# A change to a kernel

A Trainium2 kernel in raw Bass. Each change is traced through the code before it is run; then its result is given, and at the end why.

## The inputs

From the reference program:

~~~python
D_MODEL = 1024
BATCH = 1
SEQ = 1024
DEPTH = 1
DEC_BATCH = 8
DEC_SEQ = 16
PAST_LEN = 1024
CHUNK = 64
HEAD_DIM = 64
WINDOW = 128
WIN_CHUNKS = WINDOW // CHUNK
WIN_ROWS = WIN_CHUNKS * CHUNK
BAND = (WIN_CHUNKS + 1) * CHUNK
A_HEADS = 8
A_KV_HEADS = 2
A_GROUP = A_HEADS // A_KV_HEADS
A_WIDTH = A_HEADS * HEAD_DIM
A_KV_COLS = A_KV_HEADS * HEAD_DIM
B_HEADS = 4
B_V_DIM = 2 * HEAD_DIM
B_WIDTH = B_HEADS * B_V_DIM
B_QK_COLS = B_HEADS * 2 * HEAD_DIM
MIX_WIDTH = A_WIDTH + B_WIDTH
PLE_DIM = 256
Q_BLOCK = 128
NORM_EPS = 1e-6
SUBLN_EPS = 1e-5
NEG_INF = -1e30
IN_SIZES = (A_WIDTH, A_KV_COLS, A_KV_COLS, A_WIDTH, B_QK_COLS, B_QK_COLS, B_WIDTH, B_WIDTH)
IN_COLS = sum(IN_SIZES)
SPLIT_AT = tuple(int(c) for c in np.cumsum(IN_SIZES)[:-1])
kernel_name = 'hymba_swa_sink_diffattn_alibi_streaming_step'
_drawn_inputs = setup_inputs
def setup_inputs(seed: int = 0) -> dict:
    key = jax.random.key(seed)
    ks = jax.random.split(key, 24)
    f = jnp.float32
    n = lambda k, shape, s=1.0: (jax.random.normal(k, shape, f) * s).astype(f)
    return {
        'x_prompt': n(ks[0], (BATCH, SEQ, D_MODEL)),
        'x_sample': n(ks[1], (DEC_BATCH, DEC_SEQ, D_MODEL)),
        'cache_a_k': n(ks[2], (DEPTH, DEC_BATCH, WIN_ROWS, A_KV_HEADS, HEAD_DIM)),
        'cache_a_v': n(ks[3], (DEPTH, DEC_BATCH, WIN_ROWS, A_KV_HEADS, HEAD_DIM)),
        'cache_b_k': n(ks[4], (DEPTH, DEC_BATCH, PAST_LEN, B_HEADS, 2 * HEAD_DIM)),
        'cache_b_v': n(ks[5], (DEPTH, DEC_BATCH, PAST_LEN, B_HEADS, B_V_DIM)),
        'p_prompt': n(ks[6], (DEPTH, BATCH, SEQ, PLE_DIM)),
        'p_sample': n(ks[7], (DEPTH, DEC_BATCH, DEC_SEQ, PLE_DIM)),
        'pre_norm_g': 1.0 + n(ks[8], (DEPTH, D_MODEL), 0.05),
        'post_norm_g': 1.0 + n(ks[9], (DEPTH, D_MODEL), 0.05),
        'w_in': n(ks[10], (DEPTH, D_MODEL, IN_COLS), D_MODEL ** -0.5),
        'a_sinks': n(ks[11], (DEPTH, A_HEADS), 0.5),
        'b_lambda_q1': n(ks[12], (DEPTH, HEAD_DIM), 0.1),
        'b_lambda_k1': n(ks[13], (DEPTH, HEAD_DIM), 0.1),
        'b_lambda_q2': n(ks[14], (DEPTH, HEAD_DIM), 0.1),
        'b_lambda_k2': n(ks[15], (DEPTH, HEAD_DIM), 0.1),
        'b_subln_g': 1.0 + n(ks[16], (DEPTH, B_V_DIM), 0.05),
        'w_out': n(ks[17], (DEPTH, MIX_WIDTH, D_MODEL), MIX_WIDTH ** -0.5),
        'w_gate': n(ks[18], (DEPTH, D_MODEL, D_MODEL), D_MODEL ** -0.5),
        'w_ple': n(ks[19], (DEPTH, PLE_DIM, D_MODEL), PLE_DIM ** -0.5),
        'ple_norm_g': 1.0 + n(ks[20], (DEPTH, D_MODEL), 0.05),
    }
def setup_inputs(seed=0):
    import zlib
    import numpy as np
    out = dict(_drawn_inputs(seed))
    spreads = {}
    factors = {'a_sinks': 5.123, 'b_lambda_q2': 8.0, 'ple_norm_g': 3.191}
    for name, (base, spread) in spreads.items():
        noise = np.random.default_rng([zlib.crc32(name.encode()), seed]).standard_normal(out[name].shape)
        drawn = base * np.exp(spread * noise) if base else spread * noise
        out[name] = __import__('jax').numpy.asarray(drawn.astype(out[name].dtype))
    for name, factor in factors.items():
        out[name] = (out[name] * factor).astype(out[name].dtype)
    return out
~~~

## The kernel

This version passes the check below. Parts that the changes do not touch are left out, as marked.

~~~python
from contextlib import ExitStack
import numpy as np
import concourse.bass as bass
from concourse import mybir
F32 = mybir.dt.float32
F32R = mybir.dt.float32r
ALU = mybir.AluOpType
ACT = mybir.ActivationFunctionType
AX_X = mybir.AxisListType.X
P = 128
D = 1024
KT = D // P
SEQ = 1024
NT = SEQ // P
DEC = 8
DSEQ = 16
TOK = SEQ + DEC * DSEQ
TT = TOK // P
NCH = 3
RUN = TOK // NCH
PAST = 1024
CHUNK = 64
# ... lines 23 to 25 left out
HD = 64
AG = 4
BH = 4
# ... lines 29 to 35 left out
HIGHEST = 3e38
SCALE = HD ** -0.5
NZ = 8
NKV = 5
NQ = 8
NB_IN = 2 * NKV + NQ
G_IN = NB_IN // 2
def wait(eng, sem, value):
    if not isinstance(value, int) or value > 0:
        eng.wait_ge(sem, value)
def pipeline(eng, lags, pieces, period):
    most, end = max(lags), pieces[-1][0]
    def tick(group, newest, piece=None):
        for i, lag in enumerate(lags):
# ... lines 50 to 58 left out
    for last, steps in pieces:
# ... lines 60 to 73 left out
    pipeline(eng, [lag for lag, _ in steps], [(last, [step for _, step in steps])], period)
def encoder_step(nc, xT, pT, w_in, w_out, w_gate, w_ple, gains, lam_in, sinks, tables,
# ... lines 76 to 78 left out
    with ExitStack() as whole:
        qo = whole.enter_context(nc.sbuf_tensor("qo", [P, 8, TOK], F32))
# ... lines 81 to 85 left out
        w_slot = [whole.enter_context(nc.sbuf_tensor(name, [P, KT, P], dtype))
                  for name, dtype in (("w_raw", F32), ("w_hi", F32R), ("w_lo", F32R))]
        early = whole.enter_context(nc.sbuf_tensor("strip_then_z", [P, SEQ], F32))
        with ExitStack() as attention:
            at = nc.sbuf_base
            plane = attention.enter_context(nc.sbuf_tensor("plane", [P, 2 * KT * TOK], F32))
            split = nc.alloc_sbuf_tensor_at("split", [P, 2 * KT * TOK], F32R, offset=at)
            kT = plane[:, 0:5 * TOK].rearrange("p (b t) -> p b t", b=5)
            v_tok = plane[:, 5 * TOK:10 * TOK].rearrange("p (t c) -> p t c", t=TT)
            upper = plane[:, 10 * TOK:]
            x_raw, _ = gate_operands(plane)
            x_lo, x_hi = gate_operands(split)
            diff_q = DiffQ(nc, attention, early, lam_in, tables)
# ... lines 99 to 110 left out
def gate_operands(plane):
    def tiles(first):
# ... lines 113 to 118 left out
    for newest in range(last * period + max(lag for lag, _ in steps)):
        for lag, step in steps:
# ... lines 121 to 123 left out
class Maker:
    def __init__(self, nc, ctx, phase):
        self.nc, self.ctx, self.phase = nc, ctx, phase
    def sb(self, name, shape, dtype=F32):
        return self.ctx.enter_context(self.nc.sbuf_tensor(f"{self.phase}_{name}", shape, dtype))
    def ps(self, name, shape):
        return self.ctx.enter_context(self.nc.psum_tensor(f"{self.phase}_{name}", shape, F32))
    def sem(self, name):
        return self.ctx.enter_context(self.nc.semaphore(f"{self.phase}_{name}"))
class Warm:
    def __init__(self, nc, ctx):
        self.tile = ctx.enter_context(nc.sbuf_tensor("warm", [P, P], mybir.dt.bfloat16))
        self.cleared = ctx.enter_context(nc.semaphore("warm_cleared"))
# ... lines 137 to 139 left out
        for _ in range(times):
            pe.matmul(bank.rearrange("p (n c) -> p n c", c=P), self.tile[:],
                      self.tile[:, None, :].to_broadcast([P, 512 // P, P]), start=True, stop=True)
class Rsqrt:
    STEPS = 5
    def __init__(self, mk, name, rows, cols, width, eps, places=None):
        if places is None:
            places = [mk.sb(f"{name}_{what}", [rows, cols])[:] for what in ("mean", "root", "guess", "rstd")]
        self.v, self.s, self.y, self.out = places
        self.by_dve = mk.sem(name + "_dve")
        self.by_act = mk.sem(name + "_act")
        self.width, self.eps = width, eps
    def mean(self, dve, total):
        dve.tensor_scalar(self.v, total, 1.0 / self.width, self.eps, ALU.mult, ALU.add).then_inc(self.by_dve, 1)
    def scalar(self, act, before=0):
        act.wait_ge(self.by_dve, self.STEPS * before + 1)
        act.activation(self.s, self.v, ACT.Sqrt).then_inc(self.by_act, 1)
    def invert(self, dve, before=0):
        done = self.STEPS * before
        dve.wait_ge(self.by_act, before + 1)
        dve.reciprocal(self.y, self.s).then_inc(self.by_dve, 1)
        dve.wait_ge(self.by_dve, done + 2)
        dve.scalar_tensor_tensor(out=self.s, in0=self.y, scalar=-0.5, in1=self.y,
                                 op0=ALU.mult, op1=ALU.mult).then_inc(self.by_dve, 1)
        dve.wait_ge(self.by_dve, done + 3)
        dve.tensor_tensor(self.v, self.s, self.v, ALU.mult).then_inc(self.by_dve, 1)
        dve.wait_ge(self.by_dve, done + 4)
        dve.scalar_tensor_tensor(out=self.out, in0=self.v, scalar=1.5, in1=self.y,
                                 op0=ALU.add, op1=ALU.mult).then_inc(self.by_dve, 1)
        dve.wait_ge(self.by_dve, done + 5)
    def vector(self, dve, total, before=0):
        self.mean(dve, total)
        self.invert(dve, before)
def three_passes(pe, out, w_hi, w_lo, x_hi, x_lo, start, stop):
    pe.matmul(out, w_hi, x_hi, start=start, stop=False)
    pe.matmul(out, w_hi, x_lo, start=False, stop=False)
    return pe.matmul(out, w_lo, x_hi, start=False, stop=stop)
# ... lines 177 to 182 stand in the diff
    return x.rearrange("p (n c) -> p n c", n=NCH)
def project(nc, xT, w_in, gains, tables, h_dram, vnew_dram, kT_out, vT_out,
            ka_cache, va_cache, rolled_k, rolled_v, qo, kT, v_tok, upper, consts, gain, w_slot, diff_q):
# ... lines 186 to 191 stand in the diff
        rms = upper[:, 4 * TOK:5 * TOK]
        w_raw = [w_slot[0][:], upper[:, 5 * TOK:5 * TOK + KT * P].rearrange("p (k c) -> p k c", k=KT)]
        w_hi = [w_slot[1], mk.sb("w_hi1", [P, KT, P], F32R)]
# ... lines 195 to 198 left out
        x_raw = qo
        acc = [mk.ps(f"acc{s}", [P, NCH, 512]) for s in range(2)]
# ... lines 201 to 205 left out
        w_in_sem = [mk.sem(f"w_in{s}") for s in range(2)]
        v_stored, others_stored = mk.sem("v_stored"), mk.sem("others_stored")
        x_hi_done, x_lo_done = mk.sem("x_hi_done"), mk.sem("x_lo_done")
        squared, added, first_scaled = mk.sem("squared"), mk.sem("added"), mk.sem("first_scaled")
        w_hi_done, w_lo_done = mk.sem("w_hi_done"), mk.sem("w_lo_done")
        product = mk.sem("product")
# ... lines 212 to 221 stand in the diff
            return j + 2
        warm = Warm(nc, ctx)
        block = ctx.enter_context(nc.Block())
        @block.sync
        def _(sp):
            for n in range(NCH):
                sp.dma_start(run(x_raw[:, 0, :], n), run(xT[:, 0, :], n)).then_inc(x_first[n], 16)
            for k in range(1, KT):
                if k == KT // 2:
                    sp.dma_start(w_raw[1], w_in[NZ + 1]).then_inc(w_in_sem[1], 16)
                sp.dma_start(x_raw[:, k, :], xT[:, k, :]).then_inc(x_in[k], 16)
            sp.dma_start(consts[:], tables["consts"]).then_inc(consts_in, 16)
            diff_q.load(sp)
# ... lines 235 to 241 stand in the diff
                    sp.dma_start(h_dram[k], x_raw[:, k, :]).then_inc(h_stored, 16)
            sp.dma_start(rolled_k, ka_cache[:, :, DSEQ:WIN]).then_inc(others_stored, 16)
            sp.dma_start(rolled_v, va_cache[:, DSEQ:WIN, :]).then_inc(others_stored, 16)
            sp.wait_ge(v_copied, NKV * 3)
            sp.dma_start(vnew_dram, v_tok[:, TT - 1, :]).then_inc(others_stored, 16)
            sp.wait_ge(others_stored, 16 * (NKV + 3))
            sp.wait_ge(v_stored, 16 * NKV)
            sp.wait_ge(h_stored, 16 * KT)
        @block.scalar
        def _(act):
            def high(j):
                act.wait_ge(w_in_sem[j % 2], 16 * (j // 2 + 1))
                wait(act, product, j - 1)
                act.activation(w_hi[j % 2][:], w_raw[j % 2], ACT.Copy).then_inc(w_hi_done, 1)
# ... lines 256 to 258 left out
            def x_high(k):
                act.wait_ge(x_in[k], 16)
                act.activation(x_hi[:, k, :], x_raw[:, k, :], ACT.Copy,
                               scale=g_pre[:, k:k + 1]).then_inc(x_hi_done, 1)
# ... lines 263 to 273 left out
            for n in range(NCH):
                act.wait_ge(x_first[n], 16)
                act.activation(run(x_hi[:, 0, :], n), run(x_raw[:, 0, :], n), ACT.Copy,
                               scale=g_pre[:, 0:1]).then_inc(x_hi_done, 1)
# ... lines 278 to 290 left out
            for j in range(2, NB_IN):
# ... lines 292 to 295 left out
                if j == 3:
                    act.wait_ge(first_scaled, 1)
                    act.dma_start(kT_out[0], kT[:, 0, :]).then_inc(others_stored, 16)
# ... lines 299 to 302 left out
                if 2 <= j - 2 < 2 * NKV:
                    g, r = divmod(j - 2, 2)
                    if r == 0:
                        act.wait_ge(evacuated, j - 1)
                        act.dma_start(kT_out[g], kT[:, g, :]).then_inc(others_stored, 16)
                    else:
# ... lines 309 to 314 stand in the diff
            for j in range(2, NB_IN):
                pool.wait_ge(w_hi_done, splits(j))
                pool.wait_ge(product, j - 1)
                pool.tensor_tensor(w_lo[j % 2][:], w_raw[j % 2], w_hi[j % 2][:].bitcast(F32),
                                   ALU.subtract).then_inc(w_lo_done, 1)
            pool.wait_ge(w_lo_done, splits(NB_IN - 1))
        @block.tensor
        def _(pe):
# ... lines 323 to 352 left out
            def spread_squares():
                pe.wait_ge(added, KT)
                pe.wait_ge(consts_in, 16)
                for n in range(NCH):
# ... lines 357 to 363 stand in the diff
                    return
                pe.wait_ge(w_lo_done, splits(2 * g + r))
                pe.wait_ge(evacuated, 2 * g + r - 1)
                for k in range(KT):
                    if isinstance(g, int) and g == 1 and r == 0:
                        if k == NORM_AT:
                            spread_squares()
                    if isinstance(g, int) and g == 1:
# ... lines 372 to 374 left out
                            turn(0, 1)
                        elif r == 1 and k == FIRST_TURN_AT + 1:
# ... lines 377 to 386 stand in the diff
                wait(pe, v_copied, 3 * g + (0, -1, 1)[j])
                for t in range(n):
# ... lines 389 to 391 left out
            def turn_v(g, r):
                if r == 0 or isinstance(g, int) and g == 0:
                    return
                pe.wait_ge(evacuated, 2 * g + 2)
                for j in range(2):
# ... lines 397 to 403 stand in the diff
                dve.wait_ge(w_hi_done, done)
                dve.tensor_tensor(w_lo[r][:, rows, :], w_raw[r][:, rows, :], w_hi[r][:, rows, :].bitcast(F32),
                                  ALU.subtract).then_inc(w_lo_done, 1)
            def x_low(part, k, done):
                dve.wait_ge(x_hi_done, done)
                dve.scalar_tensor_tensor(out=part(x_lo[:, k, :]), in0=part(x_raw[:, k, :]), scalar=g_pre[:, k:k + 1],
                                         in1=part(x_hi[:, k, :]).bitcast(F32), op0=ALU.mult,
# ... lines 411 to 448 left out
            dve.tensor_tensor(kT[:, 0, :], kT[:, 0, :], rms, ALU.mult).then_inc(first_scaled, 1)
            dve.tensor_tensor(tmp[1], first_v, rms, ALU.mult).then_inc(first_scaled, 1)
            for j in range(2, 2 * NKV):
# ... lines 452 to 455 left out
                if r == 0:
                    to = kT[:, g, :]
                else:
                    wait(dve, v_turned, 3 * g)
                    wait(dve, v_stored, 16 * g)
                    to = tmp[1]
                dve.tensor_tensor(by_runs(to), acc_runs(r), by_runs(rms), ALU.mult).then_inc(evacuated, 1)
                k = j - 2
                dve.wait_ge(added, KT)
# ... lines 465 to 471 stand in the diff
                                         in1=by_runs(rms), op0=ALU.mult, op1=ALU.mult).then_inc(evacuated, 1)
            dve.wait_ge(evacuated, NB_IN)
class Band:
    def __init__(self, nc, ctx, sinks, tables):
        mk = Maker(nc, ctx, "band")
        self.band = mk.sb("table", [P, AG, BAND])
        self.sink_of = mk.sb("sink_of", [P, 2, AG + 1])
        self.arrived = mk.sem("arrived")
        self.sinks, self.tables = sinks, tables
    def load(self, sp):
        for m in range(2):
            for odd in range(2):
                rows, source = slice(odd * CHUNK, (odd + 1) * CHUNK), slice(m * CHUNK, (m + 1) * CHUNK)
                sp.dma_start(self.band[rows, 2 * m:2 * m + 2, :],
                             self.tables["band"][source, odd:AG:2, :]).then_inc(self.arrived, 16)
                sp.dma_start(self.sink_of[rows, m, :], self.sinks[source, :]).then_inc(self.arrived, 16)
class Ahead:
    UNITS = 5
    PER_ITEM = 4
    def __init__(self, nc, ctx, x_raw, neg_lam, sinks, tables, kb_cache, vb_cache,
                 ka_cache, va_cache, vnew_dram, h_dram, w_in, w_slot):
        mk = Maker(nc, ctx, "ahead")
        self.ring = mk.sb("ring", [P, self.UNITS * BH * 512])
# ... lines 495 to 508 left out
        self.neg_lam, self.tables, self.sinks = neg_lam, tables, sinks
        self.caches = kb_cache, ka_cache, vb_cache, va_cache, vnew_dram
        self.x_raw, self.h_dram, self.w_in, self.w_slot = x_raw, h_dram, w_in, w_slot
# ... lines 512 to 520 left out
    def load_unit(self, sp, u):
        item, part = divmod(u, self.PER_ITEM)
# ... lines 523 to 556 left out
def neg_lambda(mk, lam_in):
# ... lines 558 to 563 left out
    def vector(dve):
        dve.wait_ge(arrived, 16)
        dve.tensor_tensor(vec[:, 0:4:2, :], vec[:, 0:4:2, :], vec[:, 1:4:2, :], ALU.mult).then_inc(by_dve, 1)
# ... lines 567 to 569 left out
        dve.tensor_scalar(exps[:, 0:1], exps[:, 0:1], LAMBDA_INIT, None, ALU.add).then_inc(by_dve, 1)
# ... lines 571 to 573 left out
    def scalar(act):
        act.wait_ge(by_dve, 2)
        act.activation(exps[:], dots[:], ACT.Exp).then_inc(by_act, 1)
    return out, load, vector, scalar
class DiffQ:
    def __init__(self, nc, ctx, strip, lam_in, tables):
        mk = Maker(nc, ctx, "diff_q")
# ... lines 581 to 589 stand in the diff
        self.slot_b = [mk.sb(f"slot_b{p}", [P, P]) for p in range(2)]
        self.slot_a = [mk.sb(f"slot_a{p}", [P, P]) for p in range(2)]
        self.zeroed, self.ready, self.qo = mk.sem("zeroed"), mk.sem("ready"), qo
# ... lines 593 to 597 left out
    def place(self, pool, item, r):
        tokens = slice(SEQ + item * DSEQ, SEQ + (item + 1) * DSEQ)
        for m in range(2):
            rows = slice(m * HD, (m + 1) * HD)
            pool.tensor_copy(self.slot_b[r][rows, :].rearrange("p (h m t) -> p h m t", h=BH, m=2)[:, :, m],
                             self.qo[rows, BH:2 * BH, tokens]).then_inc(self.ready, 1)
            pool.tensor_copy(self.slot_a[r][rows, m * HD:(m + 1) * HD].rearrange("p (g t) -> p g t", g=AG),
                             self.qo[rows, 0:AG, tokens]).then_inc(self.ready, 1)
# ... lines 606 to 651 stand in the diff
        block = ctx.enter_context(nc.Block())
        @block.sync
        def _(sp):
# ... lines 655 to 658 left out
        def _(pool):
            ahead.zero_own(pool)
            ahead.keep_new_keys(pool, kT)
            ahead.split_first(pool)
# ... lines 663 to 675 stand in the diff
                    count = banks_before[i] + b
                    wait(pe, block_out, count - 1)
                    for j in range(n):
                        k = 4 * b + j
                        last = pe.transpose(blocks[:, count % 2, j * P:(j + 1) * P],
                                            prob[i % 4][:, 0, k * P:(k + 1) * P], ident)
                    last.then_inc(block_ready, 1)
            def average(i, h, t):
                pe.wait_ge(block_out, banks_before[i + 1])
                wait(pe, o_done, i - 1)
# ... lines 686 to 688 left out
                last.then_inc(av_done, 1)
            sequence([(0, scores), (3, turn), (4, average)])
        @block.vector
        def _(dve):
# ... lines 693 to 736 stand in the diff
                wait(act, av_done, i - 1)
                for b, n in banks(t):
                    count = banks_before[i] + b
                    act.wait_ge(block_ready, count + 1)
                    act.activation(turned[i % 2][:, 4 * b:4 * b + n, :],
# ... lines 742 to 757 stand in the diff
                               scale=inv[i % 8][:, 0:1]).then_inc(o_done, 1)
            sequence([(3, clear), (4, take), (0, exponent)])
            act.wait_ge(o_done, LAST)
# ... lines 761 to 766 stand in the diff
        nsink = mk.sb("nsink", [P, AG])
        slot = [spare[:, HALF * p:HALF * (p + 1)] for p in range(2)]
# ... lines 769 to 778 stand in the diff
        waited = mk.sb("waited", [P, 1])
        squares, other = (spare[:, 2 * HALF + 4 * P * i:2 * HALF + 4 * P * (i + 1)].rearrange("p (i c) -> p i c", c=P)
                           for i in range(2))
        normed = [other, squares]
        ssq = mk.sb("ssq", [P, BH * NT])
        sub = Rsqrt(mk, "sub", P, BH * NT, P, SUB_EPS)
        gain_sub = mk.sb("gain_sub", [P, 1])
        score = mk.ps("score", [P, 2, 512])
# ... lines 787 to 789 left out
        padded, nsink_done, scored = mk.sem("padded"), mk.sem("nsink_done"), mk.sem("scored")
        biased, max_ready, over_done = mk.sem("biased"), mk.sem("max_ready"), mk.sem("over_done")
        exp_done, den_done, inv_done = mk.sem("exp_done"), mk.sem("den_done"), mk.sem("inv_done")
        q_ready, scaled = mk.sem("q_ready"), mk.sem("scaled")
        block_ready, out_act, out_dve = mk.sem("block_ready"), mk.sem("out_act"), mk.sem("out_dve")
        av_done, o_out = mk.sem("av_done"), mk.sem("o_out")
# ... lines 796 to 805 left out
        def _(sp):
# ... lines 807 to 815 left out
        def _(pool):
# ... lines 817 to 825 left out
            def scale(g, r):
# ... lines 827 to 829 left out
                part = prob[item % 4][:, :, col:col + n]
# ... lines 831 to 839 left out
        def _(pe):
            def scores(g, r):
                item = 2 * g + r
                _, n = seen(g, r)
                first = (item + 1) * CHUNK - n
                pe.wait_ge(q_ready, item + 1)
                wait(pe, biased, AG * item)
                for j in range(2):
                    for m in range(2):
                        rows = slice(m * HD, (m + 1) * HD)
                        last = pe.matmul(score[:, m, j * 256:j * 256 + n],
                                         slot[r][rows, j * P:(j + 1) * P],
                                         kT[rows, 0, first:first + n], start=True, stop=True)
                last.then_inc(scored, 1)
# ... lines 854 to 862 left out
            def average(g, r):
# ... lines 864 to 867 left out
                for b in halves(g):
                    for m in range(2):
                        rows = slice(m * HD, (m + 1) * HD)
# ... lines 871 to 885 left out
        def _(dve):
            dve.wait_ge(band.arrived, 128)
            dve.wait_ge(padded, 4)
            for odd in range(2):
                rows = slice(odd * CHUNK, (odd + 1) * CHUNK)
# ... lines 891 to 894 left out
            def bias(g, r):
                item = 2 * g + r
                col, n = seen(g, r)
                dve.wait_ge(scored, item + 1)
                wait(dve, block_ready, item - 3)
                dve.memset(waited[:], 0.0)
                for s in range(AG):
                    dve.tensor_tensor_reduce(prob[item % 4][:, s, col:col + n],
                                             score[:, s // 2, (s % 2) * 256:(s % 2) * 256 + n],
                                             bias_tab[:, s, BAND - n:BAND], 1.0, HIGHEST, ALU.add, ALU.min,
                                             top[item % 4][:, s:s + 1]).then_inc(biased, 1)
                dve.wait_ge(biased, AG * (item + 1))
                dve.tensor_tensor(nmax[item % 4][:], top[item % 4][:], nsink[:], ALU.min).then_inc(max_ready, 1)
                dve.wait_ge(max_ready, item + 1)
                dve.tensor_tensor(over[item % 4][:], nmax[item % 4][:], nsink[:], ALU.subtract).then_inc(over_done, 1)
# ... lines 910 to 945 left out
            def exponent(g, r):
                item = 2 * g + r
                col, n = seen(g, r)
                act.wait_ge(over_done, item + 1)
                for s in range(AG):
                    act.activation(prob[item % 4][:, s, col:col + n], prob[item % 4][:, s, col:col + n], ACT.Exp, scale=-1.0,
                                   bias=nmax[item % 4][:, s:s + 1], accum_out=norm[item % 4][:, s:s + 1]).then_inc(exp_done, 1)
                act.activation(sink_e[item % 4][:], over[item % 4][:], ACT.Exp).then_inc(exp_done, 1)
# ... lines 954 to 988 left out
def gates_and_sample(nc, ahead, sample_q, x_raw, x_hi, x_lo, w_in, w_out, w_slot, z_sample, qo, ident):
    ROW = 2 * DSEQ
# ... lines 991 to 996 left out
        mk = Maker(nc, ctx, "smp")
        ka, va, own, new_keys = ahead.ka, ahead.va, ahead.own, ahead.new_keys
        w_raw = w_slot[0]
# ... lines 1000 to 1006 left out
        prob = mk.sb("prob", [P, PAST + 2 * P])
        turned = mk.sb("turned", [P, NB_KEYS + 2, P])
        waited = mk.sb("waited", [P, 1])
        o_b, o_a = mk.sb("o_b", [P, P]), mk.sb("o_a", [P, P])
        top, nmax, over = mk.sb("top", [P, 1]), mk.sb("nmax", [P, 2]), mk.sb("over", [P, 1])
        norm = mk.sb("norm", [P, 3])
        den = mk.sb("den", [P, 2])
        inv = [mk.sb(f"inv{p}", [P, 2]) for p in range(2)]
        coef = [mk.sb(f"coef{p}", [P, 1]) for p in range(2)]
        score = mk.ps("score", [P, 3, 512])
        blocks = mk.ps("blocks", [P, 2, 512])
        mixed = mk.ps("mixed", [P, 512])
        acc = mk.ps("acc", [P, 2, 512])
# ... lines 1020 to 1026 left out
        scored = mk.sem("scored")
        biased, max_ready, over_done = mk.sem("biased"), mk.sem("max_ready"), mk.sem("over_done")
        exp_done, den_done, inv_done = mk.sem("exp_done"), mk.sem("den_done"), mk.sem("inv_done")
        coef_done, block_ready = mk.sem("coef_done"), mk.sem("block_ready")
        out_act, out_dve = mk.sem("out_act"), mk.sem("out_dve")
        av_done, o_done, posted = mk.sem("av_done"), mk.sem("o_done"), mk.sem("posted")
# ... lines 1033 to 1104 left out
            def scores(i):
                r = i % 2
                own_tokens = slice(i * DSEQ, (i + 1) * DSEQ)
                pe.wait_ge(q_ready, PLACES * (i + 1))
                wait(pe, biased, 2 * i)
                for c in range(2):
                    ahead.wait_unit(pe, ahead.PER_ITEM * i + c)
                    keys = ahead.unit(ahead.PER_ITEM * i + c)
                    for h in range(BH):
                        rows = slice(h * ROW, (h + 1) * ROW)
                        last = pe.matmul(score[rows, c, :], slot_b[r][:, rows], keys[:, h, :], start=True, stop=True)
                    last.then_inc(k_used, 1)
                if i == 0:
                    pe.wait_ge(ahead.kept, 3)
                for h in range(BH):
                    rows = slice(h * ROW, (h + 1) * ROW)
                    pe.matmul(score[rows, 2, 0:DSEQ], slot_b[r][:, rows], new_keys[:, h + 1, own_tokens],
                              start=True, stop=True)
                pe.matmul(score_a[:, 0:DSEQ], slot_a[r][:], new_keys[:, 0, own_tokens], start=True, stop=True)
                pe.wait_ge(ahead.small_in[r], 64 * (i // 2 + 1))
                pe.matmul(score_a[:, DSEQ:DSEQ + WIN], slot_a[r][:], ka[r][:],
                          start=True, stop=True).then_inc(scored, 1)
# ... lines 1127 to 1191 left out
            def multiply(u):
                dve.wait_ge(sigmoid, u + 1)
                dve.tensor_tensor(swish[u % 2][:], acc[:, u % 2, 0:RUN], swish[u % 2][:], ALU.mult).then_inc(multiplied, 1)
            def bias(i):
                dve.wait_ge(scored, i + 1)
                wait(dve, exp_done, 3 * i)
                wait(dve, block_ready, 3 * i)
                dve.memset(waited[:], 0.0)
                dve.tensor_tensor_reduce(prob[:, 0:PAST + DSEQ], score_b, ahead.bias_b[:], 1.0, HIGHEST,
                                         ALU.add, ALU.min, nmax[:, 0:1]).then_inc(biased, 1)
                dve.tensor_tensor_reduce(prob[:, FIRST_A:PAST + 2 * P], score_a, ahead.bias_a[:], 1.0, HIGHEST,
                                         ALU.add, ALU.min, top[:]).then_inc(biased, 1)
                dve.wait_ge(biased, 2 * (i + 1))
                dve.tensor_tensor(nmax[:, 1:2], top[:], nsink[:], ALU.min).then_inc(max_ready, 1)
                dve.wait_ge(max_ready, i + 1)
                dve.tensor_tensor(over[:], nmax[:, 1:2], nsink[:], ALU.subtract).then_inc(over_done, 1)
# ... lines 1208 to 1265 left out
            def exponent(i):
                act.wait_ge(over_done, i + 1)
                wait(act, den_done, 2 * i)
                act.activation(prob[:, 0:PAST + DSEQ], prob[:, 0:PAST + DSEQ], ACT.Exp, scale=-1.0,
                               bias=nmax[:, 0:1], accum_out=norm[:, 0:1]).then_inc(exp_done, 1)
                act.activation(prob[:, FIRST_A:PAST + 2 * P], prob[:, FIRST_A:PAST + 2 * P], ACT.Exp,
                               scale=-1.0, bias=nmax[:, 1:2], accum_out=norm[:, 1:2]).then_inc(exp_done, 1)
                act.activation(norm[:, 2:3], over[:], ACT.Exp).then_inc(exp_done, 1)
# ... lines 1274 to 1308 left out
def merge(nc, w_slot, z_sample, xT, pT, w_out, w_gate, w_ple, yT, qo, ident, ones, g_sub, g_post, g_ple):
    NB = 8
    PLE0, GATE0, END = NB, 2 * NB, 3 * NB
    with ExitStack() as ctx:
        mk = Maker(nc, ctx, "mrg")
        a_hi, a_lo = mk.sb("a_hi", [P, KT, TOK], F32R), mk.sb("a_lo", [P, KT, TOK], F32R)
        mix = mk.sb("mix", [P, KT, TOK])
        x = qo
        p_emb = mk.sb("p_emb", [P, PKT, TOK])
        w_raw, w_hi, w_lo = weight_slots(mk, w_slot)
# ... lines 1319 to 1327 left out
        acc = [mk.ps(f"acc{s}", [P, NCH, 512]) for s in range(2)]
        small = mk.ps("small", [P, 2, 512])
        w_in = [mk.sem(f"w_in{s}") for s in range(2)]
# ... lines 1331 to 1340 left out
        normed, h_done = mk.sem("normed"), mk.sem("h_done")
# ... lines 1342 to 1479 left out
            def multiply(j, parts=(), between={}):
                if j > 0:
                    pe.wait_ge(w_lo_done, split_count(j))
                free_banks(j)
                for k in range(KT):
                    if k in between:
                        between[k]()
                    for s in parts:
                        pe.wait_ge(s, k + 1)
                    for n in range(NCH):
                        last = three_passes(pe, acc[j % 2][:, n, 0:RUN], w_hi[j % 2][:, k, :], w_lo[j % 2][:, k, :],
                                            run(a_hi[:, k, :], n), run(a_lo[:, k, :], n),
                                            start=(k == 0), stop=(k == KT - 1))
                last.then_inc(product, 1)
# ... lines 1494 to 1651 left out
    strip = _slopes(BH)[0] * dist
# ... lines 1653 to 1679 left out
    order = np.concatenate([a_z + window, b_z + np.arange(512)] + [c for kv in zip(ks, vs) for c in kv]
                           + [a_q + window, b_q + np.arange(512)])
# ... lines 1682 to 1690 left out
        w_in=_blocks(f["w_in"][0], order),
# ... lines 1692 to 1723 left out
~~~

## The check

Each version is built for the chip and then run in the instruction-level simulator with its race detector on. The run must end, and the outputs must be finite and agree with the reference within bounds. A version can fail by a data race, a semaphore race, a deadlock, NaN or inf, wrong values, a read of memory that it has not written, or a refusal by the build. The simulator fills memory that was never written with NaN and refuses most reads of bytes that still belong to an earlier tile.

## Change 1, to the kernel above

~~~diff
--- before.py
+++ after.py
@@ -177,6 +177,8 @@
 def weight_slots(mk, w_slot):
     own = [mk.sb(name, [P, KT, P], dtype) for name, dtype in (("w_raw1", F32), ("w_hi1", F32R), ("w_lo1", F32R))]
     return tuple([lasting, new] for lasting, new in zip(w_slot, own))
+def block_of(j):
+    return j if j < 2 * NKV else 2 * NKV + (j - 2 * NKV + BH) % NQ
 def run(x, n):
     return x[:, n * RUN:(n + 1) * RUN]
 def by_runs(x):
@@ -186,6 +188,7 @@
     ident, ones, g_pre = consts[:, 0:P], consts[:, P:2 * P], gain[:, 0:8]
     with ExitStack() as ctx:
         mk = Maker(nc, ctx, "in")
+        arena = nc.alloc_sbuf_tensor_at("opening", [P, 8 * SEQ], F32, offset=nc.sbuf_base)
         x_hi, x_lo = mk.sb("x_hi", [P, KT, TOK], F32R), mk.sb("x_lo", [P, KT, TOK], F32R)
         squares = [upper[:, s * TOK:(s + 1) * TOK] for s in range(2)]
         tmp = [upper[:, s * TOK:(s + 1) * TOK] for s in range(2, 4)]
@@ -212,10 +215,12 @@
         evacuated = mk.sem("evacuated")
         spread, mean_done, root_done, rms_done = mk.sem("spread"), mk.sem("mean"), mk.sem("root"), mk.sem("rms_done")
         v_turned, v_copied = mk.sem("v_turned"), mk.sem("v_copied")
-        h_done, h_stored = mk.sem("h_done"), mk.sem("h_stored")
+        h_done, h_stored, freed = mk.sem("h_done"), mk.sem("h_stored"), mk.sem("freed")
+        heads = DiffHeads(diff_q, arena, [acc[0][:, 0, :], acc[0][:, 2, :]], [diff_q.strip], qo, kT)
         first_v = kT[:, 4, :]
         HEAD = 2
         NORM_AT, LAST_TURN_AT, FIRST_TURN_AT = 1, 1, 4
+        OPEN_AT = (2, 3, 5)
         def acc_runs(r):
             return acc[r][:, :, 0:RUN]
         def splits(j):
@@ -235,7 +240,7 @@
             for j in range(2, NB_IN):
                 r = j % 2
                 sp.wait_ge(w_lo_done, splits(j - 2))
-                sp.dma_start(w_raw[r], w_in[NZ + j]).then_inc(w_in_sem[r], 16)
+                sp.dma_start(w_raw[r], w_in[NZ + block_of(j)]).then_inc(w_in_sem[r], 16)
                 k = j - 5
                 if 0 <= k < KT:
                     sp.wait_ge(h_done, k + 1)
@@ -309,6 +314,8 @@
                         copy_v(g)
                         act.wait_ge(evacuated, j - 1)
                         act.dma_start(vT_out[g], tmp[1]).then_inc(v_stored, 16)
+            for i in range(diff_q.OPENED):
+                heads.exponent(act, i)
         @block.gpsimd
         def _(pool):
             pool.wait_ge(w_lo_done, splits(1))
@@ -357,7 +364,7 @@
                     if n == 2:
                         pe.wait_ge(mean_done, 1)
                     pe.matmul(small[:, n % 2, 0:RUN], ones, run(total, n), start=True, stop=True).then_inc(spread, 1)
-            def multiply(g, r, turns_last=lambda g: not isinstance(g, int) or 2 <= g <= NKV):
+            def multiply(g, r, turns_last=lambda g: not isinstance(g, int) or 2 <= g <= NKV, amid=None):
                 if isinstance(g, int) and g == 0:
                     if r == 0:
                         first_blocks()
@@ -377,10 +384,14 @@
                             turn(0, 2)
                     elif r == 1 and k == LAST_TURN_AT and turns_last(g):
                         turn(g - 1, 2)
+                    if amid:
+                        amid(k)
                     for n in range(NCH):
                         last = three_passes(pe, acc[r][:, n, 0:RUN], w_hi[r][:, k, :], w_lo[r][:, k, :],
                                             run(x_hi[:, k, :], n), run(x_lo[:, k, :], n),
                                             start=(k == 0), stop=(k == KT - 1))
+                    if amid and k < KT - 1:
+                        last.then_inc(freed, 1)
                 last.then_inc(product, 1)
             def turn(g, j):
                 t0, n = ((0, 4), (4, 4), (8, 1))[j]
@@ -397,7 +408,15 @@
                     turn(g, j)
             def multiply_q(g, r):
                 multiply(g, r, turns_last=lambda g: isinstance(g, int) and g == NKV)
-            pipeline(pe, (0, 1), [(NKV, (multiply, turn_v)), (G_IN, (multiply_q, None))], 2)
+            def open_heads(k):
+                if k == OPEN_AT[0]:
+                    pe.wait_ge(evacuated, NB_IN - 1)
+                if k in OPEN_AT:
+                    heads.scores(pe, OPEN_AT.index(k))
+            def multiply_last(g, r):
+                multiply(g, r, turns_last=lambda g: False, amid=open_heads if r == 1 else None)
+            pipeline(pe, (0, 1), [(NKV, (multiply, turn_v)), (G_IN - 1, (multiply_q, None)),
+                                  (G_IN, (multiply_last, None))], 2)
         @block.vector
         def _(dve):
             def low(r, rows, done):
@@ -465,7 +484,14 @@
                 dve.scalar_tensor_tensor(out=x_raw[:, k, :], in0=x_raw[:, k, :], scalar=g_pre[:, k:k + 1],
                                          in1=rms, op0=ALU.mult, op1=ALU.mult).then_inc(h_done, 1)
             for j in range(2 * NKV, NB_IN):
-                k = j - 2 * NKV
+                k = block_of(j) - 2 * NKV
+                if j == NB_IN - 1:
+                    dve.wait_ge(diff_q.strip_in, 16)
+                    for i in range(diff_q.OPENED):
+                        dve.wait_ge(freed, -(-(2 * SEQ * i + SEQ + 512) // TOK))
+                        heads.bias(dve, i)
+                        if i > 0:
+                            heads.weigh(dve, i - 1)
                 dve.wait_ge(product, j + 1)
                 dve.wait_ge(h_stored, 16 * KT)
                 dve.scalar_tensor_tensor(out=by_runs(qo[:, k, :]), in0=acc_runs(j % 2), scalar=-SCALE,
@@ -581,9 +607,105 @@
         self.strip, self.strip_in = strip, mk.sem("strip_in")
         self.tables = tables
         self.neg_lam, self.load_lambda, self.lambda_vector, self.lambda_scalar = neg_lambda(mk, lam_in)
+        mk = Maker(nc, ctx, "diff")
+        self.nmax = [mk.sb(f"nmax{p}", [P, 2]) for p in range(2)]
+        self.norm = [mk.sb(f"norm{p}", [P, 2]) for p in range(2)]
+        self.part = [[mk.sb(f"part{i}{p}", [P, 2]) for p in range(2)] for i in range(2)]
+        self.inv = [mk.sb(f"inv{p}", [P, 2]) for p in range(8)]
+        self.coef = mk.sb("coef", [P, 1])
+        self.waited = mk.sb("waited", [P, 4])
+        self.scored, self.biased = mk.sem("scored"), mk.sem("biased")
+        self.exp_done, self.inv_done = mk.sem("exp_done"), mk.sem("inv_done")
+        self.coef_done, self.weighted = mk.sem("coef_done"), mk.sem("weighted")
+        self.topped, self.block_ready = mk.sem("topped"), mk.sem("block_ready")
+        self.stripped = mk.sem("stripped")
+        self.order = [(0, 3), (0, 2), (0, 1), (0, 7), (1, 0), (0, 6), (1, 1), (0, 5),
+                      (1, 2), (0, 4), (1, 3), (0, 0), (1, 7), (1, 4), (1, 6), (1, 5)]
+        for t in range(NT):
+            self.order += [(2, t), (3, NT - 1 - t)]
+        self.banks_before = [0]
+        for _, t in self.order:
+            self.banks_before.append(self.banks_before[-1] + 1 + (t >= 4))
+    OPENED = 3
     def load(self, sp):
         self.load_lambda(sp)
         sp.dma_start(self.strip[:], self.tables["strip"]).then_inc(self.strip_in, 16)
+    def pieces(self, i):
+        n = (self.order[i][1] + 1) * P
+        return [(c, min(512, n - c)) for c in range(0, n, 512)]
+    def biased_through(self, i, c):
+        return 2 * (self.banks_before[i] + c + 1)
+    def last_reader(self, i, c):
+        earlier = [e for e in range(i) if len(self.pieces(e)) > c]
+        return self.biased_through(earlier[-1], c) if earlier else 0
+    def topped_through(self, i):
+        return sum(t >= 4 for _, t in self.order[:i + 1])
+class DiffHeads:
+    def __init__(self, tiles, arena, score, strips, qo, kT):
+        self.tiles, self.score, self.strips, self.qo, self.kT = tiles, score, strips, qo, kT
+        self.prob = [arena[:, 2 * SEQ * p:2 * SEQ * (p + 1)].rearrange("p (m k) -> p m k", m=2) for p in range(4)]
+    def scores(self, pe, i):
+        tiles = self.tiles
+        h, t = tiles.order[i]
+        for piece, (c, n) in enumerate(tiles.pieces(i)):
+            wait(pe, tiles.biased, tiles.last_reader(i, piece))
+            for m in range(2):
+                rows = slice(m * HD, (m + 1) * HD)
+                last = pe.matmul(self.score[m][:, c:c + n], self.qo[rows, BH + h, t * P:(t + 1) * P],
+                                 self.kT[rows, h + 1, c:c + n], start=True, stop=True)
+            last.then_inc(tiles.scored, 1)
+    def bias(self, dve, i):
+        tiles = self.tiles
+        h, t = tiles.order[i]
+        strip = self.strips[h % 2]
+        n = (t + 1) * P
+        if i >= 4:
+            dve.wait_ge(tiles.block_ready, tiles.banks_before[i - 3])
+        for piece, (c, size) in enumerate(tiles.pieces(i)):
+            dve.wait_ge(tiles.scored, tiles.banks_before[i] + piece + 1)
+            dve.memset(tiles.waited[:, 2 * (i % 2) + piece:2 * (i % 2) + piece + 1], 0.0)
+            for m in range(2):
+                least = (tiles.nmax if t < 4 else tiles.part[piece])[i % 2]
+                dve.tensor_tensor_reduce(self.prob[i % 4][:, m, c:c + size], self.score[m][:, c:c + size],
+                                         strip[:, SEQ - n + c:SEQ - n + c + size],
+                                         1.0, HIGHEST, ALU.add, ALU.min,
+                                         least[:, m:m + 1]).then_inc(tiles.biased, 1)
+    def top(self, dve, i):
+        tiles = self.tiles
+        if tiles.order[i][1] >= 4:
+            dve.wait_ge(tiles.biased, tiles.biased_through(i, 1))
+            dve.tensor_tensor(tiles.nmax[i % 2][:], tiles.part[0][i % 2][:], tiles.part[1][i % 2][:],
+                              ALU.min).then_inc(tiles.topped, 1)
+    def invert(self, dve, i):
+        tiles = self.tiles
+        dve.wait_ge(tiles.exp_done, 2 * i + 2)
+        dve.reciprocal(tiles.inv[i % 8][:], tiles.norm[i % 2][:]).then_inc(tiles.inv_done, 1)
+    def mix(self, dve, i):
+        tiles = self.tiles
+        dve.wait_ge(tiles.inv_done, i + 1)
+        dve.scalar_tensor_tensor(out=tiles.coef[:], in0=tiles.inv[i % 8][:, 1:2], scalar=tiles.neg_lam[:, 0:1],
+                                 in1=tiles.norm[i % 2][:, 0:1], op0=ALU.mult, op1=ALU.mult).then_inc(tiles.coef_done, 1)
+        dve.wait_ge(tiles.coef_done, i + 1)
+        n = (tiles.order[i][1] + 1) * P
+        dve.scalar_tensor_tensor(out=self.prob[i % 4][:, 0, 0:n], in0=self.prob[i % 4][:, 1, 0:n],
+                                 scalar=tiles.coef[:, 0:1], in1=self.prob[i % 4][:, 0, 0:n],
+                                 op0=ALU.mult, op1=ALU.add).then_inc(tiles.weighted, 1)
+    def weigh(self, dve, i):
+        self.invert(dve, i)
+        self.mix(dve, i)
+    def exponent(self, act, i):
+        tiles = self.tiles
+        t = tiles.order[i][1]
+        wait(act, tiles.coef_done, i - 1)
+        n = (t + 1) * P
+        if t < 4:
+            act.wait_ge(tiles.biased, tiles.biased_through(i, 0))
+        else:
+            act.wait_ge(tiles.topped, tiles.topped_through(i))
+        for m in range(2):
+            act.activation(self.prob[i % 4][:, m, 0:n], self.prob[i % 4][:, m, 0:n], ACT.Exp,
+                           scale=-1.0, bias=tiles.nmax[i % 2][:, m:m + 1],
+                           accum_out=tiles.norm[i % 2][:, m:m + 1]).then_inc(tiles.exp_done, 1)
 class SampleQ:
     def __init__(self, nc, ctx, qo):
         mk = Maker(nc, ctx, "sample_q")
@@ -606,46 +728,22 @@
 def diff_prompt(nc, ahead, band, diff_q, o, qo, kT, v_tok, ident):
     with ExitStack() as ctx:
         mk = Maker(nc, ctx, "diff")
-        arena = ahead.ring
-        prob = [arena[:, 2 * SEQ * p:2 * SEQ * (p + 1)].rearrange("p (m k) -> p m k", m=2) for p in range(4)]
         turned = [mk.sb(f"turned{p}", [P, NT, P]) for p in range(2)]
-        nmax = [mk.sb(f"nmax{p}", [P, 2]) for p in range(2)]
-        norm = [mk.sb(f"norm{p}", [P, 2]) for p in range(2)]
-        part = [[mk.sb(f"part{i}{p}", [P, 2]) for p in range(2)] for i in range(2)]
-        inv = [mk.sb(f"inv{p}", [P, 2]) for p in range(8)]
-        coef = mk.sb("coef", [P, 1])
-        waited = mk.sb("waited", [P, 4])
-        neg_lam = ahead.neg_lam
         strips = [diff_q.strip, mk.sb("strip1", [P, SEQ])]
         score = [mk.ps(f"score{m}", [P, SEQ]) for m in range(2)]
         blocks = mk.ps("blocks", [P, 2, 512])
         mixed = [mk.ps(f"mixed{p}", [P, 512]) for p in range(2)]
-        scored, biased = mk.sem("scored"), mk.sem("biased")
-        exp_done, inv_done = mk.sem("exp_done"), mk.sem("inv_done")
-        coef_done, weighted, topped = mk.sem("coef_done"), mk.sem("weighted"), mk.sem("topped")
-        block_ready, block_out = mk.sem("block_ready"), mk.sem("block_out")
-        av_done, o_done, stripped = mk.sem("av_done"), mk.sem("o_done"), mk.sem("stripped")
-        order = []
-        for h in range(0, BH, 2):
-            for t in range(NT):
-                order += [(h, NT - 1 - t), (h + 1, t)] if h == 0 else [(h, t), (h + 1, NT - 1 - t)]
+        heads = DiffHeads(diff_q, ahead.ring, score, strips, qo, kT)
+        prob, inv = heads.prob, diff_q.inv
+        biased, weighted, block_ready = diff_q.biased, diff_q.weighted, diff_q.block_ready
+        stripped, block_out = diff_q.stripped, mk.sem("block_out")
+        av_done, o_done = mk.sem("av_done"), mk.sem("o_done")
+        order, banks_before = diff_q.order, diff_q.banks_before
         LAST = len(order)
-        banks_before = [0]
-        for _, t in order:
-            banks_before.append(banks_before[-1] + 1 + (t >= 4))
         def banks(t):
             return [(b, min(4, t + 1 - 4 * b)) for b in range(1 + (t >= 4))]
-        def pieces(t):
-            return [(c, min(512, (t + 1) * P - c)) for c in range(0, (t + 1) * P, 512)]
-        def biased_through(i, c):
-            return 2 * (banks_before[i] + c + 1)
-        def last_reader(i, c):
-            earlier = [e for e in range(i) if len(pieces(order[e][1])) > c]
-            return biased_through(earlier[-1], c) if earlier else 0
-        def topped_through(i):
-            return sum(t >= 4 for _, t in order[:i + 1])
         def sequence(steps):
-            for newest in range(LAST + max(lag for lag, _ in steps)):
+            for newest in range(diff_q.OPENED, LAST + max(lag for lag, _ in steps)):
                 for lag, step in steps:
                     if 0 <= newest - lag < LAST:
                         step(newest - lag, *order[newest - lag])
@@ -663,13 +761,7 @@
         @block.tensor
         def _(pe):
             def scores(i, h, t):
-                for piece, (c, n) in enumerate(pieces(t)):
-                    wait(pe, biased, last_reader(i, piece))
-                    for m in range(2):
-                        rows = slice(m * HD, (m + 1) * HD)
-                        last = pe.matmul(score[m][:, c:c + n], qo[rows, BH + h, t * P:(t + 1) * P],
-                                         kT[rows, h + 1, c:c + n], start=True, stop=True)
-                    last.then_inc(scored, 1)
+                heads.scores(pe, i)
             def turn(i, h, t):
                 pe.wait_ge(weighted, i + 1)
                 for b, n in banks(t):
@@ -693,44 +785,20 @@
             dve.wait_ge(diff_q.strip_in, 16)
             dve.tensor_scalar(strips[1][:], strips[0][:], 0.25, None, ALU.mult).then_inc(stripped, 1)
             def bias(i, h, t):
-                strip = strips[h % 2]
                 if i == LAST // 2:
-                    dve.wait_ge(biased, biased_through(i - 1, len(pieces(order[i - 1][1])) - 1))
+                    dve.wait_ge(biased, diff_q.biased_through(i - 1, len(diff_q.pieces(i - 1)) - 1))
                     dve.wait_ge(stripped, 1)
                     for old in strips:
                         dve.tensor_scalar(old[:], old[:], 0.0625, None, ALU.mult).then_inc(stripped, 1)
                 dve.wait_ge(stripped, 3 if i >= LAST // 2 else 1)
-                n = (t + 1) * P
-                if i >= 4:
-                    dve.wait_ge(block_ready, banks_before[i - 3])
-                for piece, (c, size) in enumerate(pieces(t)):
-                    dve.wait_ge(scored, banks_before[i] + piece + 1)
-                    dve.memset(waited[:, 2 * (i % 2) + piece:2 * (i % 2) + piece + 1], 0.0)
-                    for m in range(2):
-                        least = (nmax if t < 4 else part[piece])[i % 2]
-                        dve.tensor_tensor_reduce(prob[i % 4][:, m, c:c + size], score[m][:, c:c + size],
-                                                 strip[:, SEQ - n + c:SEQ - n + c + size],
-                                                 1.0, HIGHEST, ALU.add, ALU.min,
-                                                 least[:, m:m + 1]).then_inc(biased, 1)
+                heads.bias(dve, i)
             def top(i, h, t):
-                if t >= 4:
-                    dve.wait_ge(biased, biased_through(i, 1))
-                    dve.tensor_tensor(nmax[i % 2][:], part[0][i % 2][:], part[1][i % 2][:],
-                                      ALU.min).then_inc(topped, 1)
+                heads.top(dve, i)
             def invert(i, h, t):
-                dve.wait_ge(exp_done, 2 * i + 2)
-                dve.reciprocal(inv[i % 8][:], norm[i % 2][:]).then_inc(inv_done, 1)
-            def factor(i, h, t):
-                dve.wait_ge(inv_done, i + 1)
-                dve.scalar_tensor_tensor(out=coef[:], in0=inv[i % 8][:, 1:2], scalar=neg_lam[:, 0:1],
-                                         in1=norm[i % 2][:, 0:1], op0=ALU.mult, op1=ALU.mult).then_inc(coef_done, 1)
-            def weigh(i, h, t):
-                dve.wait_ge(coef_done, i + 1)
-                n = (t + 1) * P
-                dve.scalar_tensor_tensor(out=prob[i % 4][:, 0, 0:n], in0=prob[i % 4][:, 1, 0:n],
-                                         scalar=coef[:, 0:1], in1=prob[i % 4][:, 0, 0:n],
-                                         op0=ALU.mult, op1=ALU.add).then_inc(weighted, 1)
-            sequence([(0, bias), (1, invert), (0, top), (1, factor), (1, weigh)])
+                heads.invert(dve, i)
+            def mix(i, h, t):
+                heads.mix(dve, i)
+            sequence([(0, bias), (1, invert), (0, top), (1, mix)])
         @block.scalar
         def _(act):
             def clear(i, h, t):
@@ -742,16 +810,7 @@
                                    blocks[:, count % 2, 0:n * P].rearrange("p (k c) -> p k c", k=n),
                                    ACT.Copy).then_inc(block_out, 1)
             def exponent(i, h, t):
-                wait(act, coef_done, i - 1)
-                n = (t + 1) * P
-                if t < 4:
-                    act.wait_ge(biased, biased_through(i, 0))
-                else:
-                    act.wait_ge(topped, topped_through(i))
-                for m in range(2):
-                    act.activation(prob[i % 4][:, m, 0:n], prob[i % 4][:, m, 0:n], ACT.Exp,
-                                   scale=-1.0, bias=nmax[i % 2][:, m:m + 1],
-                                   accum_out=norm[i % 2][:, m:m + 1]).then_inc(exp_done, 1)
+                heads.exponent(act, i)
             def take(i, h, t):
                 act.wait_ge(av_done, i + 1)
                 act.activation(o[:, 8 * h + t, :], mixed[i % 2][:, 0:P], ACT.Copy,
@@ -761,6 +820,7 @@
 def window_prompt(nc, ahead, band, sample_q, diff_o, spare, qo, kT, v_tok, ident, g_sub):
     NORM = NCHUNK // 4
     HALF = 2 * P
+    SMALL = 3 * HALF + 14 * P
     with ExitStack() as ctx:
         mk = Maker(nc, ctx, "win")
         bias_tab = band.band
@@ -769,10 +829,8 @@
         prob = [mk.sb(f"prob{p}", [P, AG, 2 * P]) for p in range(4)]
         turned = [mk.sb("turned0", [P, 2, AG * P])[:],
                   spare[:, 3 * HALF + 6 * P:3 * HALF + 14 * P].rearrange("p (b c) -> p b c", b=2)]
-        top = [mk.sb(f"top{p}", [P, AG]) for p in range(4)]
-        nmax = [mk.sb(f"nmax{p}", [P, AG]) for p in range(4)]
-        over = [mk.sb(f"over{p}", [P, AG]) for p in range(4)]
-        sink_e = [mk.sb(f"sink_e{p}", [P, AG]) for p in range(4)]
+        top, nmax, over, sink_e = ([spare[:, SMALL + AG * (4 * i + p):SMALL + AG * (4 * i + p + 1)] for p in range(4)]
+                                   for i in range(4))
         norm = [mk.sb(f"norm{p}", [P, AG]) for p in range(4)]
         den = [mk.sb(f"den{p}", [P, AG]) for p in range(4)]
         inv = [mk.sb(f"inv{p}", [P, AG]) for p in range(4)]
~~~

### Trace

1. Hunks in diff order.
- `block_of`: j below 10 unchanged; j = 10..17 maps to 14, 15, 16, 17, 10, 11, 12, 13.
- `project` start: `arena` "opening", [P, 8192] F32, placed at `nc.sbuf_base` just before `x_hi` and `x_lo`.
- Semaphore `freed`; `heads` over acc[0] banks 0 and 2; `OPEN_AT = (2, 3, 5)`.
- SP: weight block index goes through `block_of`.
- ACT: `exponent` for items 0, 1, 2 after its loop.
- PE: `amid` callback, `freed` increments, `multiply_last`.
- DVE: `k = block_of(j) - 10`; at j = 17, bias for items 0..2 and weigh for 0, 1.
- `DiffQ`: small tiles, semaphores, `order` and `banks_before` move here. `DiffHeads` holds the steps.
- `diff_prompt`: uses `DiffHeads` on `ahead.ring`; `sequence` begins at `OPENED`; `factor` and `weigh` merge into `mix`.
- `window_prompt`: `top, nmax, over, sink_e` move to `spare` from element 2560 to 2624.

2. Does the block permutation match on both sides? SP loads `w_in[NZ + block_of(j)]` and DVE writes `qo[:, block_of(j) - 10, :]`. For j = 10 the weight is block 14 and the target is qo 4; j = 13 gives 17 and 7; j = 14 gives 10 and 0; j = 17 gives 13 and 3. The host order puts `a_q` first and `b_q` second, so qo 4..7 still hold the diff heads. The weights follow the data; this closes.

3. Are the operands of the early scores ready? At k = 2 of j = 17 PE runs `pe.wait_ge(evacuated, NB_IN - 1)`, which is 17. That is j = 16 evacuated, so acc[0] is free and qo 4 (j = 10) and kT 1 (j = 2) are written. Items 0..2 are all h = 0, so only qo 4 and kT 1 are read. DVE's j = 17 write goes to qo 3. DVE evacuates j = 16 before entering the new block, so the wait can be met.

4. PSUM. acc[0] takes banks 0..2 and acc[1] banks 3..5 if allocation is in code order. The early scores write into one 512-column bank per m, in banks 0 and 2. The K = 64 matmuls use different row tiles but different banks, so the row-tile collision that the Trainium skill describes under PSUM does not arise. The open accumulation in acc[1] lies in other banks, so `start=True` on the scores clears none of its written-bits.

5. Can a write to the arena hit live `x_hi`? "opening" and `x_hi` start at the same base if the placed allocation leaves the base alone; that builder code is not printed, and the verdict does not rest on it. Tile k of `x_hi` covers elements 1152k to 1152k + 1151. Item i ends at most at 2048i + 1024 + 512. The `freed` wait gives ceil(1536/1152) = 2, ceil(3584/1152) = 4, ceil(5632/1152) = 5. After k, `freed` is k + 1, so the waits mean k = 1, 3 and 4 done, while the items reach tiles 1, 3 and 4. The arena's 32768 bytes stay inside `x_hi`'s 36864, so `x_lo` is untouched. The tensor-engine page of the Trainium skill says matmuls complete in program order, so one increment on the last matmul covers the earlier ones and the earlier blocks.

6. Deadlock in the opening.
- k = 2: scores(0), `scored` 1. Its `biased` wait is zero.
- DVE: `freed` 2, `scored` 1, bias(0), `biased` 2.
- k = 3: scores(1) waits `biased` 2; met.
- DVE: `freed` 4 comes after the k = 3 products; bias(1), `biased` 4; weigh(0) waits `exp_done` 2.
- ACT: its loop ends with work needing `product` 16 at most in the printed lines; exponent(0) waits `biased` 2.
- k = 5: scores(2) waits `biased` 4, and does not need weigh(0).
- DVE: `freed` 5, `scored` 3, bias(2); weigh(1) waits `exp_done` 4.
- ACT: exponent(2) waits `coef_done` 1, met by weigh(0).

`freed` gets 7 increments and product comes at k = 7, so every wait has a source.

7. Small tiles. bias(2) rewrites nmax[0], which exponent(0) reads: weigh(0) already waited `exp_done` 2. exponent(2) rewrites norm[0]: `coef_done` 1 shows the mix of item 0 has read it. In `mix`, `coef` is read after `coef_done` i + 1 and `inv` after `inv_done` i + 1, so the same-engine reads have waits. The reduce outputs are read by ACT after `biased`.

8. `neg_lam` is now read inside `project`. `diff_q.load(sp)` runs there, but the lines that call `lambda_vector` and the vector's last lines are left out. Whether its final write is waited upon cannot be told, so nothing is charged to it. The strip is covered by `dve.wait_ge(diff_q.strip_in, 16)`.

9. Handover to `diff_prompt`. At newest = 3 PE does scores(3) and turn(0); DVE does bias(3), invert(2), top(3), mix(2); ACT does clear(0) and exponent(3). Items 0..2 had scores, bias and exponent, and 0, 1 had weigh, so each step runs exactly once per item. scores(3) waits `last_reader(3, 0)` = 6, met by bias(2); piece 1 has no earlier reader. Its `scored` values are 4 and 5, against `banks_before[3]` = 3. exponent(3) waits `coef_done` 2 and `topped` 1. The semaphores live in `attention`, so their counts carry over.

10. Unfinished ACT work at the block's end: exponent(2) has no ACT wait after it. Its users are invert(2) with `exp_done` 6 and then mix(2); top(3) writes nmax[1], not nmax[0]. bias(4), which writes nmax[0], comes after invert(2). The open tail is covered.

11. PSUM handover: `score` takes banks 0, 1 and 2, 3, so score[0] piece 0 is bank 0 and score[1] piece 0 is bank 2, the same banks as the early ones. `biased` 6 guards them. Bank 3 was acc[1], read by the evacuation before `dve.wait_ge(evacuated, NB_IN)`.

12. Items 0..2 in the arena are later read through `ahead.ring`. This needs ring's address to equal the base at `project`'s entry. `ring` is the first tile of `Ahead`, and `project`'s own tiles are released before; the lines that place `Ahead` and `Band` are left out. Prob offsets 2048p are the same in both, and 8192 fits ring's 10240.

13. New order. The first 16 items hold (0, 0..7) and (1, 0..7), each once; the second 16 hold heads 2 and 3. The strip rescale at i = 16 still falls between head pairs. A middle trip, i = 8, item (1, 2): bias waits `block_ready` `banks_before[5]`, given by turn(4), which PE issues at newest 7 before scores(8). prob reuse is four deep. At the end, newest 35 runs turn(32), skipped, and average(31); `o_done` 32 is reached. inv[i % 8] is rewritten only after average(i + 3) waited for an `o_done` beyond item i.

14. Window tiles. The old last use of `spare` ends at 3·256 + 14·128 = 2560 and the new tiles take 2560..2623, four columns each, with no overlap among them. If `spare` is upper (6912) less 32·128 for the diff output, 2816 elements remain; that size is not printed. Each column is written before it is read. Space grows by 148 bytes of small tiles in `project` before padding, and the window gives 256 back; the total cannot be formed.

15. Weighing: no printed line gives a fault. The riskiest new access is DVE writing prob over live `x_hi`, closed by `dve.wait_ge(freed, -(-(2 * SEQ * i + SEQ + 512) // TOK))`. What remains open is the ring's address, the `neg_lam` completion and the size of `spare`. The forecast is a pass.

Verdict before the run: it passes the check (chance of passing: 75 in 100).

### Result

The version was refused by the build.

~~~text
AssertionError: SBUF tensor opening_50 offset=146320 not aligned to 32
  line 1768, in kernel: encoder_step(nc, tables=table_args, **args)
  line 99, in encoder_step: project(nc, xT, w_in, gains, tables, h_dram, vnew_dram, kT_out, vT_out,
  line 191, in project: arena = nc.alloc_sbuf_tensor_at("opening", [P, 8 * SEQ], F32, offset=nc.sbuf_base)
~~~

## Trying a fix

The build refuses `opening_50` because its start, 146320, is 32 · 4572 + 16. The line added at 191 hands `nc.sbuf_base` to a placed allocation. The last SBUF tile before it is `waited` in `DiffQ`, also added: [P, 4] F32, 16 bytes per partition; only semaphores and lists follow. An end 16 bytes past a multiple of 32 fits tiles that are aligned where they start, though the allocator's code is not printed. A repair must supply an aligned base that is also the start of `x_hi` and, likely, of `Ahead`'s `ring`. Widening `waited` to eight columns moves the base to 146336 = 32 · 4573, for placed and ordinary tiles alike. Rounding only the offset would trust the allocator to round equally. The other placed tensor, `split`, comes earlier and was not refused.

~~~diff
--- before.py
+++ after.py
@@ -614,5 +614,5 @@
         self.inv = [mk.sb(f"inv{p}", [P, 2]) for p in range(8)]
         self.coef = mk.sb("coef", [P, 1])
-        self.waited = mk.sb("waited", [P, 4])
+        self.waited = mk.sb("waited", [P, 8])
         self.scored, self.biased = mk.sem("scored"), mk.sem("biased")
         self.exp_done, self.inv_done = mk.sem("exp_done"), mk.sem("inv_done")
~~~

The base becomes 146336, so the alignment assertion holds, and `x_hi` can start on the same byte. The extra columns are never addressed; no count or wait changes. Space grows by at most 16 bytes per partition, likely none if `x_hi` was rounded up to 146336 anyway. What remains is what the refusal hid: the total space, the left-out place of `ring`, the completion of `neg_lam` and the size of `spare`. A pass is likelier than not. Chance of passing: 74 in 100.

The patched version read memory that it had not written, or went out of bounds.

~~~text
RuntimeError: Attempt to read data for sbuf tensor ahead_ring (id: 43) accessed memory that's potentially conflicting with
  - opening_50 (line 191, 
~~~

### A second try, on top of the first

The first fault is gone: `opening_50` is accepted by the build, and another fault that the refusal hid now shows. The message is cut after its first entry. In `project`, `heads.bias` and `heads.exponent` write items 0 to 2 through the handle `opening`. `diff_prompt` builds its `DiffHeads` on `ahead.ring`, so turn(0) and mix(2) would read those bytes through a tensor that did not write them. The simulator counts them as still belonging to the earlier tensor, even where both addresses agree. The line with `DiffHeads(diff_q, ahead.ring, ...)` sets it off. The repair can carry the same handle over. `diff_q` is passed to both functions, so it can hold it without touching left-out calls; `ring` likely keeps the bytes reserved. The other tiles carried over, such as `nmax` and `inv`, already keep one handle in `DiffQ`.

~~~diff
--- before.py
+++ after.py
@@ -189,5 +189,5 @@
     with ExitStack() as ctx:
         mk = Maker(nc, ctx, "in")
-        arena = nc.alloc_sbuf_tensor_at("opening", [P, 8 * SEQ], F32, offset=nc.sbuf_base)
+        arena = diff_q.arena = nc.alloc_sbuf_tensor_at("opening", [P, 8 * SEQ], F32, offset=nc.sbuf_base)
         x_hi, x_lo = mk.sb("x_hi", [P, KT, TOK], F32R), mk.sb("x_lo", [P, KT, TOK], F32R)
         squares = [upper[:, s * TOK:(s + 1) * TOK] for s in range(2)]
@@ -734,5 +734,5 @@
         blocks = mk.ps("blocks", [P, 2, 512])
         mixed = [mk.ps(f"mixed{p}", [P, 512]) for p in range(2)]
-        heads = DiffHeads(diff_q, ahead.ring, score, strips, qo, kT)
+        heads = DiffHeads(diff_q, diff_q.arena, score, strips, qo, kT)
         prob, inv = heads.prob, diff_q.inv
         biased, weighted, block_ready = diff_q.biased, diff_q.weighted, diff_q.block_ready
~~~

Every read and write of `prob` in both blocks now names `opening`, so no byte changes owner at the handover. No wait, count or space total moves. The ring's own units must be loaded through `ring` before they are read, which takes the bytes back. The risk is `ring` not starting at 146336, so that another tile overlaps the arena, or a load into units 0 to 3 that the left-out lines order loosely. A pass is likelier than not. Chance of passing: 77 in 100.

The patched version passed the check.

The run confirms both repairs in the simulator: the aligned base and one handle for `prob`. No version was run on a chip. The first patch cures the build fault; neither patch adds a wait. The first try asked too much where it said that the aligned base must also be the start of `x_hi`: item 2 ends by element 5632 of the arena and the five freed tiles hold 5760, so a start a few bytes into `x_hi` would also have kept the items inside the freed tiles. That `ring` "likely keeps the bytes reserved" was a guess at left-out lines, and whether `ring` starts where `opening` does stays unshown. The alignment depends on where the last tile before the placement ends: a tile added after `waited` whose size is not a multiple of 32 bytes per partition could spoil it.

## Why change 1 failed

A tensor placed by hand with only its `offset` given, as here, must start at a multiple of 32; the rule comes from the build's assertion. The passing kernel uses the same form for `split`, with `at = nc.sbuf_base`. What comes directly before it is `early`, 1024 · 4 = 4096 bytes per partition, a size that likely kept that base aligned.

The second rule is the simulator's: it refuses most reads, through another tensor over the same bytes, of data written through one placed tensor while the bytes still belong to the first. Before the change, `prob` was a view of `ahead.ring` throughout `diff_prompt`, so the items were written and read through one tensor. The change moved the first writes into `project`, before the handover. If both tensors start on the same byte, naming `diff_q.arena` leaves the addresses as they were; if they do not, it also makes the reads find the data. In the first case the second patch only quiets the simulator's check, and the program does the same as before it. The runs do not tell which case holds, because the lines that place `Ahead` are left out.

On a chip. The build refuses this version, so no program exists and nothing reaches a chip.

The trace in hindsight. No step tested the offset's alignment. Step 5 came nearest: "Tile k of `x_hi` covers elements 1152k to 1152k + 1151" takes the view and `x_hi` to share a start. It left open only whether placement moves the base, not whether the base is aligned.

Step 14 summed the new tiles to 148 bytes and spoke of padding. It did not ask what end they leave for the `offset=nc.sbuf_base` that follows. Comparing `waited`, `[P, 4]`, with the 4096-byte `early` before `split` would have raised the question.

Step 12 came nearest to the second fault. It saw that the items are later read through `ahead.ring`, but asked only whether the addresses agree, not whether the simulator lets another tensor read the bytes. The check's own text says that it refuses most reads of bytes that still belong to an earlier tile. Whether the addresses differ was not shown. For reading these items the patched version does not need them to agree, because it hands `diff_q.arena` to `diff_prompt`. Step 15 then said "no printed line gives a fault", which is false: the placement at `nc.sbuf_base` and the `DiffHeads` built on `ahead.ring` are both printed in the diff, and each led to a refusal. The counts of steps 9 and 13 recompute correctly.

To carry over. When a change places a raw Bass tensor at `nc.sbuf_base`, work out that base modulo 32 from the tiles allocated just before it. A last tile whose size is not a multiple of 32 bytes per partition, such as 4, 8 or 16, can leave it unaligned, even where an earlier placement of the same form was accepted. When data outlives the block that wrote it, hand on the same tensor handle, because the simulator refuses most reads of it through another tensor over the same bytes.
